# A change to a kernel

A Trainium2 kernel in raw Bass. Each change is traced through the code before it is run; then its result is given, and at the end why.

## The inputs

From the reference program:

~~~python
D_MODEL = 1024
BATCH = 1
SEQ = 512
DEPTH = 2
CHUNK = 64
N_A_LAYERS = DEPTH // 2
N_B_LAYERS = DEPTH - N_A_LAYERS
A_HEADS = 8
A_HEAD_K = 128
A_HEAD_V = 128
A_QK_WIDTH = A_HEADS * A_HEAD_K
A_V_WIDTH = A_HEADS * A_HEAD_V
A_CONV = 4
A_CONV_WIDTH = 2 * A_QK_WIDTH + A_V_WIDTH
A_IN_WIDTH = 2 * A_QK_WIDTH + 2 * A_V_WIDTH + 2 * A_HEADS
B_HEADS = 16
B_HEAD_DIM = 64
B_WIDTH = B_HEADS * B_HEAD_DIM
LEFT_CHUNKS = 8
BAND = (LEFT_CHUNKS + 1) * CHUNK
REL_CLIP = 256
FFN_DIM = 2816
FFN_CONV = 3
EPS = 1e-6
NEG_INF = -1e30
N_MIXERS = 2
N_A_LAYERS_2 = (DEPTH + 1) // 2
N_B_LAYERS_2 = DEPTH // 2
NORM_EPS = 1e-5
D_FF = 4 * D_MODEL
N_MOD = 6
S5_WIDTH = D_MODEL
S5_GROUP = 16
S5_GROUPS = S5_WIDTH // S5_GROUP
S5_STATE = 64
S5_CHUNK = 128
S5_DT_MIN = 0.001
S5_DT_MAX = 0.1
M2_D_INNER = 2 * D_MODEL
M2_HEADDIM = 64
M2_HEADS = M2_D_INNER // M2_HEADDIM
M2_GROUPS = 4
M2_HPG = M2_HEADS // M2_GROUPS
M2_STATE = 128
M2_CONV = 4
M2_CHUNK = 128
M2_DT_MIN = 0.001
def setup_inputs(seed=0):
    out = dict(first_inputs(seed))
    for name, value in second_inputs(seed + 1).items():
        if name != "x":
            out[name + "_2"] = value
    return out
def setup_inputs(seed=0):
    import zlib
    import numpy as np
    out = dict(_drawn_inputs(seed))
    spreads = {}
    factors = {'a_out_norm': 4.13,
     'kv_norm': 8.0,
     'b_norm': 8.0,
     'b_rel_bias': 5.776,
     'f_norm': 2.758,
     'f_conv_b': 5.638,
     'norm_mix_g_2': 2.798,
     's5_lambda_re_2': 64.0,
     's5_lambda_im_2': 50.52,
     's5_log_dt_2': 57.92,
     's5_b_re_2': 64.0,
     's5_b_im_2': 64.0,
     's5_c_re_2': 64.0,
     's5_c_im_2': 64.0,
     's5_b_glu_2': 8.0,
     'm2_conv_b_2': 8.0,
     'm2_d_2': 25.608,
     'm2_norm_g_2': 4.203}
    for name, (base, spread) in spreads.items():
        noise = np.random.default_rng([zlib.crc32(name.encode()), seed]).standard_normal(out[name].shape)
        drawn = base * np.exp(spread * noise) if base else spread * noise
        out[name] = jnp.asarray(drawn.astype(out[name].dtype))
    for name, factor in factors.items():
        out[name] = (out[name] * factor).astype(out[name].dtype)
    return out
~~~

## The kernel

This version passes the check below. Parts that the changes do not touch are left out, as marked.

~~~python
from contextlib import ExitStack
import numpy as np
import concourse.bass as bass
from concourse import mybir
F32 = mybir.dt.float32
F32R = mybir.dt.float32r
ALU = mybir.AluOpType
ACT = mybir.ActivationFunctionType
AX = mybir.AxisListType
P = 128
T = 512
TT = T // P
D = 1024
KD = D // P
SLOT = 2048
# ... lines 16 to 20 left out
F_START = (0, 8, 16)
BH = 16
BD = 64
# ... lines 24 to 35 left out
SLOTS = {}
# ... lines 37 to 42 left out
    SLOTS[_name] = TOTAL
# ... lines 44 to 56 left out
def ge(eng, sem, value):
    if isinstance(value, int) and value <= 0:
        return
    eng.wait_ge(sem, value)
def turns(eng, count, step, body, peel=False, start=0):
    if peel:
        body(start)
        start += step
    if start < count:
        if count - start == step:
            body(start)
        else:
            with eng.Fori(start // step, count // step) as i:
                body(i * step if step > 1 else i)
def ds(start, size):
    return slice(start, start + size) if isinstance(start, int) else bass.ds(start, size)
def build(nc, t, out):
    ctx = ExitStack()
    with ctx:
        def sb(name, shape, dt=F32):
            return ctx.enter_context(nc.sbuf_tensor(name, shape, dt))
        def sem(name):
            return ctx.enter_context(nc.semaphore(name))
        w_raw = [sb(f"w_raw{i}", [P, SLOT]) for i in range(2)]
        w_hi = [sb(f"w_hi{i}", [P, SLOT], F32R) for i in range(2)]
        w_lo = [sb(f"w_lo{i}", [P, SLOT], F32R) for i in range(2)]
# ... lines 83 to 85 left out
        ident = sb("ident", [P, P])
# ... lines 87 to 97 left out
        def at(name, kb, shape, dt=F32):
            size = 4 * int(np.prod(shape[1:]))
            assert kb * 1024 + size <= room, (name, kb, size, room)
            return nc.alloc_sbuf_tensor_at(name, shape, dt, offset=arena + int(kb * 1024))
        bank = [ctx.enter_context(nc.psum_tensor(f"bank{i}", [P, 512], F32)) for i in range(8)]
        def pcol(name, i=0):
            return par[:, PAR[name] + i:PAR[name] + i + 1] if isinstance(i, int) else par[:, bass.ds(i + PAR[name], 1)]
        raw_landed = [sem("raw_landed0"), sem("raw_landed1")]
        hi_done = sem("hi_done")
        lo_done = sem("lo_done")
        gemm_ready = sem("gemm_ready")
        bank_free = sem("bank_free")
# ... lines 110 to 112 left out
        x_hi = at("x_hi", 0, [P, KD, T], F32R)
        x_lo = at("x_lo", 16, [P, KD, T], F32R)
        sq = at("sq", 32, [P, 2, T])
        xt = at("xt", 36, [P, 2, T])
        def sp_slots(sp, base, count, load, peel=False):
            def body(i):
                for s in range(2):
                    ge(sp, lo_done, base + i + s - 1)
                    for dst, src in load(i + s, s):
                        sp.dma_start(dst, src).then_inc(raw_landed[s], 16)
            turns(sp, count, 2, body, peel)
        def sp_slot(sp, n, load):
            ge(sp, lo_done, n - 1)
            for dst, src in load:
                sp.dma_start(dst, src).then_inc(raw_landed[n % 2], 16)
        def halves(w, s, col, kt=KD, k0=0):
            hk = kt // 2
            raw = w_raw[s][:, 0:kt * 256].rearrange("p (k n) -> p k n", n=256)
            return [(raw[:, 0:hk, :], w[:, ds(k0, hk), ds(col, 256)]),
                    (raw[:, hk:kt, :], w[:, ds(k0 + hk, kt - hk), ds(col, 256)])]
# ... lines 133 to 135 left out
        def rows_k(w):
            return w.rearrange("(k p) n -> p k n", p=P)
        def landed(n):
            return n * 16 + 32
# ... lines 140 to 144 left out
        def split_hi(act, n, s, value):
            act.wait_ge(raw_landed[s], value)
            ge(act, gemm_ready, 2 * n - 2)
            act.activation(w_hi[s][:, :], w_raw[s][:, :], ACT.Copy).then_inc(hi_done, 1)
        def act_slots(act, name, evac, first=0, count=None, step=2, base=None, peel=False, evac_first=False):
            base = SLOTS[name] if base is None else base
            count = slot_count(name) if count is None else count
            def body(i, ahead=True):
                for s in range(step):
                    n = base + first + i + s
                    if evac_first:
                        evac(first + i + s, s)
                    if ahead or s < step - 2:
                        split_hi(act, n + 2, s % 2, landed(base + first + i + s - s % 2 + 2))
                    if not evac_first:
                        evac(first + i + s, s)
# ... lines 161 to 166 left out
            def body(i):
                for s in range(2):
                    n = first + i + s
                    pool.wait_ge(hi_done, n + 1)
                    ge(pool, gemm_ready, 2 * n - 2)
                    for part in (slice(0, SLOT // 2), slice(SLOT // 2, SLOT)):
                        op = pool.tensor_tensor(w_lo[s][:, part], w_raw[s][:, part], w_hi[s][:, part].bitcast(F32),
                                                ALU.subtract)
                    op.then_inc(lo_done, 1)
# ... lines 176 to 179 left out
        def three(pe, dst, hi_l, lo_l, hi_r, lo_r, start, stop):
            pe.matmul(dst, hi_l, hi_r, start=start, stop=False)
            pe.matmul(dst, hi_l, lo_r, start=False, stop=False)
            return pe.matmul(dst, lo_l, hi_r, start=False, stop=stop)
        def first_turn(pe, base, rhs_hi, rhs_lo, ready, kt=KD, ready_hi=None, before=None):
            pe_slot_start(pe, base)
            for k in range(kt):
# ... lines 187 to 195 left out
                for o in range(2):
                    mm = pe.matmul(bank[o][:, :], w_hi[0][:, cols[o]], rhs_lo[:, k, :], start=False, stop=(k == kt - 1))
                    if k == kt - 1:
                        mm.then_inc(gemm_ready, 1)
            slot_body(pe, base + 1, rhs_hi, rhs_lo, kt, (1,))(0)
        def projection(pe, name, rhs_hi, rhs_lo, ready, kt=KD, count=None, base=None, ready_hi=None, before=None):
            base = SLOTS[name] if base is None else base
            first_turn(pe, base, rhs_hi, rhs_lo, ready, kt, ready_hi, before)
            turns(pe, slot_count(name) if count is None else count, 2, slot_body(pe, base, rhs_hi, rhs_lo, kt), start=2)
        def normed(lots):
            return lambda k: (n_lo, KD * lots + k + 1)
        def normed_hi(lots):
            return lambda k: (n_hi, KD * lots + k + 1)
        def slot_body(pe, base, rhs_hi, rhs_lo, kt=KD, parities=(0, 1)):
            def body(i):
                for s in parities:
                    pe_slot_start(pe, base + i + (s - parities[0]))
                    for o in range(2):
                        for k in range(kt):
                            c = slice(k * 256 + o * P, k * 256 + o * P + P)
                            mm = three(pe, bank[2 * s + o][:, :], w_hi[s][:, c], w_lo[s][:, c],
                                       rhs_hi[:, k, :], rhs_lo[:, k, :], k == 0, k == kt - 1)
                        mm.then_inc(gemm_ready, 1)
            return body
        def slot_half(pe, s, o, rhs_hi, rhs_lo, kt=KD):
# ... lines 221 to 224 left out
            mm.then_inc(gemm_ready, 1)
        n_sq, n_acc, n_ss, n_std, n_rcp, n_bc = (sem("n_" + n) for n in "sq acc ss std rcp bc".split())
        n_xt, n_hi, n_lo = sem("n_xt"), sem("n_hi"), sem("n_lo")
        hn_sq, hn_ss, hn_std, hn_rcp, hn_bc, hn_hi, hn_lo = (sem("hn_" + n) for n in "sq ss std rcp bc hi lo".split())
# ... lines 229 to 237 left out
        def square(dve, c, k, o, sqs, sem_h, value):
# ... lines 239 to 242 left out
            if isinstance(k, int) and k == KD - 1:
# ... lines 244 to 258 left out
                mm = pe.matmul(bank[4][:, j:j + 1], sqs[0][:, 1, j * P:j * P + P], ones[:, 0:1], start=False, stop=(j == TT - 1))
            mm.then_inc(n_ss, 1)
        def norm_spread_pe(pe, c):
            pe.wait_ge(n_rcp, c + 1)
            for j in range(TT):
# ... lines 264 to 277 stand in the diff
                           scale=1.0 / D).then_inc(n_std, 1)
            if split:
                norm_hi(act, lots, slot, shift)
        def norm_root(dve, c):
# ... lines 282 to 298 stand in the diff
                    dve.wait_ge(n_lo, KD * lots + k - 1)
                dve.scalar_tensor_tensor(xt[:, k % 2, :], h[:, k, :], g(k), RSTD, ALU.mult, ALU.mult).then_inc(n_xt, 1)
                if k >= 1:
                    low(k - 1)
            low(KD - 1)
        def add_h(dve, base, i, s, c, sqs):
            for o in range(2):
                n = 2 * (base + i) + o + 1
                dve.wait_ge(gemm_ready, n)
                hk = h[:, ds(i * 2 + o, 1), :]
                dve.tensor_tensor(hk, bank[2 * s + o][:, :], hk, ALU.add).then_inc(bank_free, 1)
                if c is not None:
                    square(dve, c, i * 2 + o, o, sqs, bank_free, n)
        x_tok = at("x_tok", 40, [P, TT, D])
        x_t, h_in = sem("x_t"), sem("h_in")
        def load_sp(sp):
            sp.dma_start(ident[:, :], t["ident"]).then_inc(const_in, 16)
# ... lines 316 to 333 left out
        def load_act(act):
            act.wait_ge(ones_set, 4)
            act.wait_ge(x_in, 16)
            for c in range(TT):
                act.activation(x_sq[:, c, :], x_tok[:, c, :], ACT.Square, accum_out=ncol[:, 0, c:c + 1]).then_inc(n_acc, 1)
            act.wait_ge(n_acc, TT)
            act.activation(ncol[:, 1, :], ncol[:, 0, :], ACT.Sqrt, bias=eps_col[:, 0:1], scale=1.0 / D).then_inc(n_std, 1)
# ... lines 341 to 450 left out
        def a_in_act(act):
            def split(n):
                split_hi(act, n, n % 2, landed(n - n % 2))
            def taps(pos):
                for o in range(2):
                    act.wait_ge(gemm_ready, 2 * pos + o + 1)
                    act.activation(qkv(a_tile(pos) + o), bank[2 * (pos % 2) + o][:, :], ACT.Copy,
                                   scale=pcol("a_conv", 3 * 24 + a_tile(pos) + o)).then_inc(tap_first, 1)
# ... lines 459 to 689 left out
        def head_sums_pe(pe, count, base, sums, per_row=1, first=0, some=None):
# ... lines 691 to 701 left out
        def head_spread_pe(pe, count, nth, used, per=1):
# ... lines 703 to 831 left out
        def then32_pe(pe, e):
            b_v, b_u = (bank[6], bank[7]) if e == 0 else (bank[4], bank[5])
# ... lines 834 to 843 left out
        def then32_dve(dve, e):
            b_v, b_u = (bank[6], bank[7]) if e == 0 else (bank[4], bank[5])
# ... lines 846 to 1055 left out
            def body(i):
                for s in range(2):
                    add_h(dve, base, i + s, s, c, SQ_B)
# ... lines 1059 to 1071 left out
        ADA_FFN = (((0, 1, 1, 2, 1, 2, 1, 2), (2, 2, 2, 2)), ((1, 2, 1, 2, 1, 2, 1, 2), (2, 2, 2, 2)), ((2, 2, 2, 2, 1, 1), (0, 0, 0, 0)))
        ADA_MLP = 2
        def ada_start(c, part, i):
            before = [ADA_FFN[d][p] for d in range(3) for p in range(2) if (d, p) < (c, part)]
# ... lines 1076 to 1101 left out
        def ffn_pe(pe, f, lots):
            for c in range(3):
# ... lines 1104 to 1129 left out
                projection(pe, f"f{f}_dn{c}", act_hi, act_lo,
                           lambda k: (f_lo, 22 * f + F_START[c] + k + 1), F_CHUNKS[c],
                           ready_hi=lambda k: (f_hi, 22 * f + F_START[c] + k + 1))
# ... lines 1133 to 1152 left out
        def ffn_act(act, f, lots):
            if f == 0:
                act.activation(cond[:, :], par[:, PAR["cond"]:PAR["cond"] + 8], ACT.Silu).then_inc(cond_in, 1)
            for c in range(3):
                base = SLOTS[f"f{f}_up{c}"]
                tile0 = 22 * f + F_START[c]
                def up(i, s):
# ... lines 1160 to 1162 left out
                    act.activation(y_gate[:, s, :], bank[2 * s][:, :], ACT.Identity, bias=pcol("f_conv_b", i + (44 * f + F_START[c])),
                                   scale=pcol("f_conv", i + (3 * 44 * f + 88 + F_START[c]))).then_inc(f_g, 1)
                    act.wait_ge(gemm_ready, 2 * n + 2)
                    act.activation(y_val[:, s, :], bank[2 * s + 1][:, :], ACT.Identity,
                                   bias=pcol("f_conv_b", i + (44 * f + 22 + F_START[c])),
                                   scale=pcol("f_conv", i + (3 * 44 * f + 88 + 22 + F_START[c]))).then_inc(f_v, 1)
# ... lines 1169 to 1199 left out
        def ffn_dve(dve, f, c_norm):
# ... lines 1201 to 1208 left out
            for c in range(3):
                base = SLOTS[f"f{f}_up{c}"]
                tile0 = 22 * f + F_START[c]
                def up(i):
                    for s in range(2):
                        j = i + (tile0 + s)
                        ada(c, 0, i + s)
                        for o, y, first, col in ((0, y_gate, f_g, 0), (1, y_val, f_v, 22)):
                            dve.wait_ge(first, j + 1)
                            for d in (1, 2):
                                if d == 2:
                                    dve.wait_ge(f_tap, 2 * j + o + 1)
                                dve.scalar_tensor_tensor(
                                    y[:, s, d:T], bank[2 * s + o][:, 0:T - d],
                                    pcol("f_conv", i + (3 * 44 * f + 44 * (2 - d) + col + F_START[c] + s)), y[:, s, d:T],
                                    ALU.mult, ALU.add).then_inc(f_tap if d == 1 else bank_free, 1)
                        dve.wait_ge(f_silu, j + 1)
                        dve.wait_ge(bank_free, 2 * (base + i + s) + 2)
                        dve.tensor_tensor(y_gate[:, s, :], y_gate[:, s, :], y_val[:, s, :], ALU.mult).then_inc(f_a, 1)
                        dve.wait_ge(f_hi, j + 1)
                        dve.tensor_tensor(act_lo[:, ds(i + s, 1), :], y_gate[:, s, :],
                                          act_hi[:, ds(i + s, 1), :].bitcast(F32), ALU.subtract).then_inc(f_lo, 1)
# ... lines 1231 to 1250 left out
            dve.scalar_tensor_tensor(gain[:, f, 0:8], mod[:, f, 8:16], 1.0, par[:, PAR["mix_g"] + 8 * f:PAR["mix_g"] + 8 * f + 8],
                                     ALU.add, ALU.mult).then_inc(mod_done, 1)
            dve.scalar_tensor_tensor(gain[:, f, 8:16], mod[:, f, 32:40], 1.0, par[:, PAR["mlp_g"] + 8 * f:PAR["mlp_g"] + 8 * f + 8],
                                     ALU.add, ALU.mult).then_inc(mod_done, 1)
        qT = at("qT", 40, [P, KD, T])
# ... lines 1256 to 1276 stand in the diff
                    sp.wait_ge(at_sb, 8 * (j // 2 - 1))
                sp.dma_start(strip[j % 4][:, :], t["strips"][j]).then_inc(at_strip[j // 2 % 2], 16)
        def strip_pool(pool, first, end):
            for j in range(first, end):
                pool.wait_ge(at_strip[j // 2 % 2], 32 * (j // 4) + 32)
                pool.memset(strip[j % 4][0:64, 448:512], NEG).then_inc(at_mask, 1)
        def v_pe(pe):
            def body(i):
                for s in range(2):
                    pe_slot_start(pe, SLOTS["b_v"] + i + s)
                    for o in range(2):
                        for c in (2 * o, 2 * o + 1):
                            tc = slice(c * P, c * P + P)
                            for k in range(KD):
                                wc = slice(k * 256, k * 256 + 256)
                                mm = three(pe, bank[2 * s + o][:, (c % 2) * 256:(c % 2) * 256 + 256], x_hi[:, k, tc], x_lo[:, k, tc],
# ... lines 1293 to 1303 stand in the diff
                    act.activation(kT[:, ds(2 * i + o, 1), :], bank[2 * s + o][:, :], ACT.Copy).then_inc(bank_free, 1)
            def v_out(i, s):
                for o in range(2):
                    act.wait_ge(gemm_ready, 2 * (SLOTS["b_v"] + i) + o + 1)
# ... lines 1308 to 1430 stand in the diff
            squares_start(dve, c_next, SQ_B)
            for k in range(KD):
                dve.scalar_tensor_tensor(h[:, k, :], h[:, k, :], pcol("final_norm", k), RSTD, ALU.mult, ALU.mult).then_inc(mid_done, 1)
                if k:
                    add_square(dve, c_next, k - 1, (k - 1) % 2, SQ_B)
# ... lines 1436 to 1449 left out
        s_tmp = [at(f"s_tmp{i}", at_kb, [P, 9, 64]) for i, at_kb in enumerate((32, 34.25, 128.25, 130.5))]
# ... lines 1451 to 1472 left out
        (s_dve, s_act, b_dve, b_pe, b_ev, s_tab, s_out, s_pe, s_st, s_yh, s_lo) = (
            sem(n) for n in "s_dve s_act b_dve b_pe b_ev s_tab s_out s_pe s_st s_yh s_lo".split())
        b_sto, s_put, s_get, s_wl, s_vl = ([sem(f"{n}{i}") for i in range(2)] for n in ("b_sto", "s_put", "s_get", "s_wl", "s_vl"))
# ... lines 1476 to 1489 left out
        def s_par_act(act):
            act.wait_ge(g_dve, 6)
            act.activation(sc(DT), par[:, PAR["log_dt"]:PAR["log_dt"] + 32], ACT.Exp).then_inc(s_act, 1)
            act.wait_ge(s_dve, 1)
            act.activation(sc(RR), sc(RA), ACT.Exp).then_inc(s_act, 1)
# ... lines 1495 to 1705 left out
        S_TABLES = 48 * 4 + 32
# ... lines 1707 to 1801 left out
        def s_y_pe(pe, j):
# ... lines 1803 to 1810 left out
            def dst(k, g):
# ... lines 1812 to 1899 left out
            def split(n):
                split_hi(act, n, n % 2, landed(n - n % 2))
# ... lines 1902 to 1986 left out
            def body(i):
                for s in range(2):
                    dve.wait_ge(g_sig, i + s + 1)
                    dve.wait_ge(gemm_ready, 2 * (SLOTS["s_glu"] + i + s) + 2)
                    dve.scalar_tensor_tensor(glu[:, 2 + s, :], bank[2 * s + 1][:, :], pcol("s5_b_glu", i + s), glu[:, s, :],
                                             ALU.add, ALU.mult).then_inc(bank_free, 2)
                    dve.wait_ge(bank_free, 2 * (SLOTS["s_glu"] + i + s) + 2)
                    hk = token_order(h[:, ds(i + s, 1), :], False)
                    dve.scalar_tensor_tensor(hk, token_order(glu[:, 2 + s, :], True), modc(0, 16 + i + s), hk, ALU.mult, ALU.add).then_inc(g_h, 1)
                    square(dve, c, i + s, s, SQ_B, g_h, i + s + 1)
# ... lines 1997 to 2155 left out
        def m_in_act(act):
# ... lines 2157 to 2160 left out
            def conv(i, s):
                for o in range(2):
                    j = 2 * i + o
                    act.wait_ge(gemm_ready, 2 * (base + i) + o + 1)
                    act.activation(xb(j), bank[2 * s + o][:, :], ACT.Identity, bias=pcol("m_conv_b", j),
                                   scale=pcol("m_conv", j + 3 * 24)).then_inc(tap_first, 1)
# ... lines 2167 to 2240 left out
        X_BANK, C_BANK, Y_BANK, N_BANK, S_BANK = bank[2], (bank[3], bank[7]), bank[4], bank[5], bank[6]
# ... lines 2242 to 2275 left out
        def ssd_pe(pe):
# ... lines 2277 to 2302 left out
            def main(v):
# ... lines 2304 to 2309 left out
                for j in range(8):
                    dst = Y_BANK[64 * (j % 2):64 * (j % 2) + 64, (j // 2) * P:(j // 2) * P + P]
# ... lines 2312 to 2502 left out
        def gnorm_pool(pool):
            def low(first, count):
                for j in range(first, first + count):
                    pool.wait_ge(hn_hi, 8 + j + 1)
                    pool.tensor_tensor(y_lo[:, j, :], xbc[:, j, :], y_hi[:, j, :].bitcast(F32), ALU.subtract).then_inc(hn_lo, 1)
# ... lines 2508 to 2512 left out
        def m_out_pe(pe):
# ... lines 2514 to 2526 left out
            def body(i, skip=0):
                for s4 in range(skip, 4):
                    n, s, pair = base + i + s4, s4 % 2, s4 // 2
# ... lines 2530 to 2557 left out
        def m_out_dve(dve, c):
            base = SLOTS["m_out"]
            squares_start(dve, c, SQ_B)
            def body(i):
                for pair in range(2):
                    for o in range(2):
                        dve.wait_ge(gemm_ready, 2 * (base + i + 2 * pair + 1) + o + 1)
                        hk = h[:, ds(i + (2 * pair + o), 1), :]
                        dve.scalar_tensor_tensor(hk, bank[2 * pair + o][:, :], modc(1, 16 + i + (2 * pair + o)), hk,
                                                 ALU.mult, ALU.add).then_inc(bank_free, 2)
                        square(dve, c, i + (2 * pair + o), o, SQ_B, bank_free, i * 2 + 2 * (base + 2 * pair + o + 1))
# ... lines 2569 to 2575 left out
        def end_pe(pe, c, lots):
            def turn(k):
                pe.wait_ge(n_xt, KD * lots + k + 1)
                if k == 3:
                    pe.wait_ge(bank_free, 2 * TOTAL)
# ... lines 2581 to 2590 left out
        def end_scale_act(act):
            for k in range(KD):
                act.wait_ge(bank_free, 2 * TOTAL - KD + k + 1)
                act.activation(hg[:, k, :], h[:, k, :], ACT.Copy, scale=pcol("final_g", k)).then_inc(n_xt, 1)
# ... lines 2595 to 2601 left out
        def end_dve(dve, c):
            dve.wait_ge(n_std, c + 1)
            dve.reciprocal(ncol[:, 2, :], ncol[:, 1, :]).then_inc(n_rcp, 1)
# ... lines 2605 to 2610 left out
        def end_sp(sp):
            dst = out.rearrange("b (c p) d -> p (b c) d", p=P)
            for e in range(2):
                by_a = sum(k < 4 * e + 4 for k in by_act)
                sp.wait_ge(h_in, KD + 4 * e + 4 - by_a)
                sp.wait_ge(out_act, by_a)
                sp.dma_start(dst[:, :, e * 512:e * 512 + 512], o_tok[:, :, e * 512:e * 512 + 512]).then_inc(stored, 16)
            sp.wait_ge(stored, 32)
        block = ctx.enter_context(nc.Block())
        @block.sync
        def _(sp):
            load_sp(sp)
# ... lines 2623 to 2632 stand in the diff
            m_in_sp(sp)
            ssd_sp(sp)
            m_out_sp(sp)
            mlp_sp(sp, 1)
            end_sp(sp)
        @block.gpsimd
        def _(pool):
            done = [0]
            def upto(name, more=2):
                n = min(SLOTS[name] + more, TOTAL)
                pool_slots(pool, done[0], n - done[0])
                done[0] = n
            pool_slots(pool, 0, 10)
            below_pool(pool)
            done[0] = 10
            upto("a_out")
# ... lines 2649 to 2657 stand in the diff
            done[0] = SLOTS["m_out"] + 2
            pool_slots(pool, done[0], TOTAL - done[0])
        @block.scalar
        def _(act):
# ... lines 2662 to 2664 left out
            across_act(act)
            onorm_act(act)
            act_slots(act, "a_out", no_read)
            norm_act(act, 1, 0, 1, slot=SLOTS["f0_up0"])
# ... lines 2669 to 2677 stand in the diff
            ffn_act(act, 1, 5)
            norm_act(act, 4, 0, split=False)
            mid_act(act, 5)
            norm_act(act, 5, 1, 5, shift=lambda k: mod[:, 0, k:k + 1], slot=SLOTS["s_in"])
            s5_act(act)
            glu_act(act)
            norm_act(act, 6, 1, 6, shift=lambda k: mod[:, 0, 24 + k:25 + k], slot=SLOTS["p0"])
            mlp_act(act, 0)
            norm_act(act, 7, 1, 7, shift=lambda k: mod[:, 1, k:k + 1], slot=SLOTS["m_in"])
# ... lines 2687 to 2689 left out
            act_slots(act, "m_out", no_read)
            norm_act(act, 8, 1, 8, shift=lambda k: mod[:, 1, 24 + k:25 + k], slot=SLOTS["p1"])
            mlp_act(act, 1)
            end_scale_act(act)
            norm_act(act, 9, 1, split=False)
            end_act(act, 9)
        @block.tensor
        def _(pe):
# ... lines 2698 to 2701 left out
            pairs_pe(pe)
            across_pe(pe)
            onorm_pe(pe)
            a_out_pe(pe)
# ... lines 2706 to 2713 stand in the diff
            norm_pe(pe, 4, SQ_X)
            norm_pe(pe, 5, SQ_B)
            s5_pe(pe, 5)
            glu_pe(pe)
# ... lines 2718 to 2727 left out
        def _(dve):
            load_dve(dve)
            norm_dve(dve, 0, 0, lambda k: pcol("a_norm", k))
# ... lines 2731 to 2736 left out
            norm_dve(dve, 1, 1, lambda k: pcol("f_norm", k), slot=SLOTS["f0_up0"])
            s_par_dve(dve)
            ffn_dve(dve, 0, 2)
            for q in range(2):
# ... lines 2741 to 2747 stand in the diff
            ffn_dve(dve, 1, 4)
            mid_dve(dve, 4, 5)
            norm_dve(dve, 5, 5, lambda k: gainc(0, k), shift=lambda k: mod[:, 0, k:k + 1], slot=SLOTS["s_in"])
            s5_dve(dve)
            s_rest_dve(dve)
            glu_dve(dve, 6)
            norm_dve(dve, 6, 6, lambda k: gainc(0, 8 + k), shift=lambda k: mod[:, 0, 24 + k:25 + k], slot=SLOTS["p0"])
            mlp_dve(dve, 0, 7)
            norm_dve(dve, 7, 7, lambda k: gainc(1, k), shift=lambda k: mod[:, 1, k:k + 1], slot=SLOTS["m_in"])
# ... lines 2757 to 2759 left out
            norm_dve(dve, 8, 8, lambda k: gainc(1, 8 + k), shift=lambda k: mod[:, 1, 24 + k:25 + k], slot=SLOTS["p1"])
            mlp_dve(dve, 1, 9)
            end_dve(dve, 9)
def lay_out(inp):
# ... lines 2764 to 2767 left out
    parts = {
        "a_norm": cols(a("a_norm")), "kv_norm": cols(a("kv_norm")), "b_norm": cols(a("b_norm")),
# ... lines 2770 to 2819 left out
~~~

## The check

Each version is built for the chip and then run in the instruction-level simulator with its race detector on. The run must end, and the outputs must be finite and agree with the reference within bounds. A version can fail by a data race, a semaphore race, a deadlock, NaN or inf, wrong values, a read of memory that it has not written, or a refusal by the build. The simulator fills memory that was never written with NaN and refuses most reads of bytes that still belong to an earlier tile. The race detector takes semaphore waits and drains, with what follows from them, as order. Queue order serves between TensorE's matmuls and transposes, except in the row-tile case below; on another engine it does not order a compute instruction's write after an earlier compute instruction's read, whatever the distance. It also counts as data races, when nothing orders them, two engines on one PSUM bank and 32-partition quadrant, reads included; two matmuls from different row tiles of one tiling mode into one bank and quadrant; and two Pool instructions in which different Q7 cores both read or both write the same 16 partitions, the cores being counted from each operand's start partition. A wait on an engine's compute instruction covers its earlier compute instructions. Most reads of SBUF or PSUM bytes last written under another tensor's name are refused, padding included.

## Change 1, to the kernel above

~~~diff
--- before.py
+++ after.py
@@ -264,14 +264,15 @@
                 mm = pe.matmul(bank[5][:, j * P:j * P + P], ncol[:, 2, j:j + 1].to_broadcast([P, P]), ident[:, :],
                                start=True, stop=True)
             mm.then_inc(n_bc, 1)
-        def norm_hi(act, lots, slot, shift=None):
+        def norm_hi(act, lots, slot, shift=None, ks=range(KD), dst=None):
+            dst = x_hi if dst is None else dst
             ge(act, gemm_ready, 2 * slot)
-            for k in range(KD):
+            for k in ks:
                 act.wait_ge(n_xt, KD * lots + k + 1)
                 if shift is None:
-                    act.activation(x_hi[:, k, :], xt[:, k % 2, :], ACT.Copy).then_inc(n_hi, 1)
+                    act.activation(dst[:, k, :], xt[:, k % 2, :], ACT.Copy).then_inc(n_hi, 1)
                 else:
-                    act.activation(x_hi[:, k, :], xt[:, k % 2, :], ACT.Identity, bias=shift(k)).then_inc(n_hi, 1)
+                    act.activation(dst[:, k, :], xt[:, k % 2, :], ACT.Identity, bias=shift(k)).then_inc(n_hi, 1)
         def norm_act(act, c, eps, lots=0, shift=None, split=True, slot=0):
             act.wait_ge(n_ss, c)
             act.activation(ncol[:, 1, :], bank[4][:, 0:TT], ACT.Sqrt, bias=eps_col[:, eps:eps + 1],
@@ -282,17 +283,18 @@
             dve.wait_ge(n_std, c + 1)
             dve.reciprocal(ncol[:, 2, :], ncol[:, 1, :]).then_inc(n_rcp, 1)
             dve.wait_ge(n_bc, c + 1)
-        def norm_dve(dve, c, lots, g, shift=None, slot=0, root=True):
+        def norm_dve(dve, c, lots, g, shift=None, slot=0, root=True, dst=None):
+            d_hi, d_lo = (x_hi, x_lo) if dst is None else dst
             if root:
                 norm_root(dve, c)
             ge(dve, gemm_ready, 2 * slot)
             def low(k):
                 dve.wait_ge(n_hi, KD * lots + k + 1)
                 if shift is None:
-                    dve.tensor_tensor(x_lo[:, k, :], xt[:, k % 2, :], x_hi[:, k, :].bitcast(F32),
+                    dve.tensor_tensor(d_lo[:, k, :], xt[:, k % 2, :], d_hi[:, k, :].bitcast(F32),
                                       ALU.subtract).then_inc(n_lo, 1)
                 else:
-                    dve.scalar_tensor_tensor(x_lo[:, k, :], xt[:, k % 2, :], shift(k), x_hi[:, k, :].bitcast(F32),
+                    dve.scalar_tensor_tensor(d_lo[:, k, :], xt[:, k % 2, :], shift(k), d_hi[:, k, :].bitcast(F32),
                                              ALU.add, ALU.subtract).then_inc(n_lo, 1)
             for k in range(KD):
                 if k >= 2:
@@ -1256,21 +1258,49 @@
         kT = at("kT", 56, [P, KD, T])
         v_tok = at("v_tok", 72, [P, TT, D])
         strip = [at(f"strip{i}", at_kb, [P, T]) for i, at_kb in enumerate((88, 90, 126, 128))]
-        prob = [at(f"prob{i}", at_kb, [P, T]) for i, at_kb in enumerate((92, 94, 102, 104, 106, 108, 110, 112))]
-        sbank = [bank[i] for i in (0, 1, 6, 7)]
-        probT = [at(f"probT{i}", at_kb, [P, TT, P]) for i, at_kb in enumerate((96, 98, 114, 116))]
-        acol = at("acol", 100, [P, 3, 8])
-        (at_mask, at_s, at_sb, at_m, at_e, at_rs, at_pn, at_t, at_tc, at_o, at_hi, at_lo) = (
-            sem(n) for n in "at_mask at_s at_sb at_m at_e at_rs at_pn at_t at_tc at_o at_hi at_lo".split())
+        xq_hi = at("xq_hi", 92, [P, KD, T], F32R)
+        xq_lo = at("xq_lo", 108, [P, KD, T], F32R)
+        prob = [at(f"prob{i}", 2 * i, [P, T]) for i in range(8)]
+        probT = [at(f"probT{i}", 16 + 2 * i, [P, TT, P]) for i in range(6)]
+        acol = at("acol", 28, [P, 3, 8])
+        o_hi = at("o_hi", 40, [P, KD, T], F32R)
+        o_lo = at("o_lo", 56, [P, KD, T], F32R)
+        sbank = [bank[i] for i in (2, 3, 6)]
+        tbank = [bank[i] for i in (7, 5)]
+        (at_mask, at_s, at_sb, at_m, at_e, at_rs, at_pn, at_t, at_tc, at_td, at_o, at_hi, at_lo) = (
+            sem(n) for n in "at_mask at_s at_sb at_m at_e at_rs at_pn at_t at_tc at_td at_o at_hi at_lo".split())
         at_strip = [sem(f"at_strip{i}") for i in range(2)]
-        def kvq_sp(sp):
-            wkv, wq = rows_k(t["w_kv"]), rows_k(t["b_w_q"][0])
+        UNITS, DUOS, PAIRS = 64, 32, 8
+        BQ, BO = SLOTS["b_q"], SLOTS["b_out"]
+        QH = 2 * KD
+        def unit_of(u):
+            return 2 * (u // 8) + u % 2, u % 8 // 2
+        def width(u):
+            return P * (unit_of(u)[1] + 1)
+        def on_dve(u):
+            return u % 8 == 6
+        def copied(eng, u):
+            same = sum(1 for v in range(u + 1) if on_dve(v) == on_dve(u))
+            eng.wait_ge(at_td if on_dve(u) else at_tc, same)
+        def kv_sp(sp):
+            wkv = rows_k(t["w_kv"])
             sp_slots(sp, SLOTS["b_k"], 8, lambda i, s: halves(wkv, s, i * 256))
+        def attn_sp(sp):
+            wq, wo = rows_k(t["b_w_q"][0]), rows_k(t["b_w_out"][0])
             sp.wait_ge(b_dve, 16)
             for q in range(2):
                 sp.wait_ge(b_sto[q], 48 * 4)
             strip_sp(sp, 0, 4)
-            sp_slots(sp, SLOTS["b_q"], 4, lambda i, s: halves(wq, s, i * 256))
+            sp_slots(sp, BQ, 4, lambda i, s: halves(wq, s, i * 256))
+            def out_load(i):
+                sp_slot(sp, BO + i, halves(wo, i % 2, i * 256))
+            out_load(0)
+            strip_sp(sp, 4, 10)
+            out_load(1)
+            strip_sp(sp, 10, 14)
+            out_load(2)
+            strip_sp(sp, 14, BH)
+            out_load(3)
         def strip_sp(sp, first, end):
             for j in range(first, end):
                 if j >= 4 and j % 2 == 0:
@@ -1293,11 +1323,10 @@
                                            w_hi[s][:, wc], w_lo[s][:, wc], k == 0, k == KD - 1)
                         mm.then_inc(gemm_ready, 1)
             turns(pe, 4, 2, body)
-        def kvq_pe(pe, lots):
+        def kv_pe(pe, lots):
             projection(pe, "b_k", x_hi, x_lo, normed(lots), ready_hi=normed_hi(lots))
             v_pe(pe)
-            projection(pe, "b_q", x_hi, x_lo, normed(lots + 1), ready_hi=normed_hi(lots + 1))
-        def kv_act(act):
+        def kv_act(act, lots):
             def k_out(i, s):
                 for o in range(2):
                     act.wait_ge(gemm_ready, 2 * (SLOTS["b_k"] + i) + o + 1)
@@ -1308,123 +1337,220 @@
                     act.activation(v_tok[:, 2 * o:2 * o + 2, ds(i * 256, 256)],
                                    bank[2 * s + o][:, :].rearrange("p (c n) -> p c n", c=2), ACT.Copy).then_inc(bank_free, 1)
             act_slots(act, "b_k", k_out, evac_first=True)
-            act_slots(act, "b_v", v_out, evac_first=True)
-        def q_act(act):
-            def q_out(i, s):
-                for o in range(2):
-                    act.wait_ge(gemm_ready, 2 * (SLOTS["b_q"] + i) + o + 1)
-                    act.activation(qT[:, ds(2 * i + o, 1), :], bank[2 * s + o][:, :], ACT.Copy,
-                                   scale=-float(BD) ** -0.5).then_inc(bank_free, 1)
-            act_slots(act, "b_q", q_out)
-        def unit_of(u):
-            return 2 * (u // 8) + u % 2, u % 8 // 2
-        def attn_scores_pe(pe, n):
-            for u in range(4 * n, 4 * n + 4):
+            act_slots(act, "b_v", v_out, count=2, evac_first=True)
+            norm_hi(act, lots, 0, ks=range(0, 4), dst=xq_hi)
+            v_out(2, 0)
+            attn_split_act(act, BQ)
+            norm_hi(act, lots, 0, ks=range(4, KD), dst=xq_hi)
+            v_out(3, 1)
+            attn_split_act(act, BQ + 1)
+        def attn_split_act(act, n):
+            split_hi(act, n, n % 2, landed(n - n % 2))
+        def q_part_pe(pe, m, lots):
+            h, k = m // KD, m % KD
+            n, o = BQ + h // 2, h % 2
+            s = n % 2
+            if k == 0:
+                if o == 0:
+                    pe.wait_ge(lo_done, n + 1)
+                pe.wait_ge(bank_free, 2 * n - 3 + o if h < 2 else 2 * n - 1 + o)
+            if h == 0:
+                pe.wait_ge(*normed(lots)(k))
+            c = slice(k * 256 + o * P, k * 256 + o * P + P)
+            mm = three(pe, bank[o][:, :], w_hi[s][:, c], w_lo[s][:, c], xq_hi[:, k, :], xq_lo[:, k, :], k == 0, k == KD - 1)
+            if k == KD - 1:
+                mm.then_inc(gemm_ready, 1)
+        def out_part_pe(pe, i, k):
+            n = BO + i
+            s = n % 2
+            if k == 0:
+                pe.wait_ge(lo_done, n + 1)
+            pe.wait_ge(at_hi, k + 1)
+            pe.wait_ge(at_lo, k + 1)
+            for o in range(2):
+                if k == 0 and i == 0:
+                    pe.wait_ge(bank_free, 2 * n - 1 + o)
+                if k == 0 and i == 1 and o == 0:
+                    pe.wait_ge(at_sb, UNITS)
+                c = slice(k * 256 + o * P, k * 256 + o * P + P)
+                mm = three(pe, bank[2 * s + o][:, :], w_hi[s][:, c], w_lo[s][:, c], o_hi[:, k, :], o_lo[:, k, :], k == 0, k == KD - 1)
+                if k == KD - 1:
+                    mm.then_inc(gemm_ready, 1)
+        def attn_scores_pe(pe, d):
+            if d % 4 == 0:
+                pe.wait_ge(bank_free, 2 * BQ + d // 4 + 1)
+            for u in (2 * d, 2 * d + 1):
                 j, it = unit_of(u)
                 r = slice(64 * (j % 2), 64 * (j % 2) + 64)
-                ge(pe, at_sb, u - 3)
-                pe.matmul(sbank[u % 4][:, 0:P * (it + 1)], qT[r, j // 2, it * P:it * P + P], kT[r, j // 2, 0:P * (it + 1)],
+                ge(pe, at_sb, u - 2)
+                pe.matmul(sbank[u % 3][:, 0:width(u)], qT[r, j // 2, it * P:it * P + P], kT[r, j // 2, 0:width(u)],
                           start=True, stop=True).then_inc(at_s, 1)
-        def attn_turn_pe(pe, n):
-            for u in range(4 * n, 4 * n + 4):
-                it = unit_of(u)[1]
+        def attn_turn_pe(pe, d):
+            for u in (2 * d, 2 * d + 1):
                 pe.wait_ge(at_pn, u + 1)
-                ge(pe, at_tc, u - 1)
-                for c in range(it + 1):
-                    mm = pe.transpose(bank[2 + u % 2][:, c * P:c * P + P], prob[u % 8][:, c * P:c * P + P], ident[:, :])
+                if u >= 2:
+                    copied(pe, u - 2)
+                for c in range(unit_of(u)[1] + 1):
+                    mm = pe.transpose(tbank[u % 2][:, c * P:c * P + P], prob[u % 8][:, c * P:c * P + P], ident[:, :])
                 mm.then_inc(at_t, 1)
-        def attn_values_pe(pe, n):
-            if n % 2 == 0:
-                ge(pe, at_lo, n // 2 - 1)
-            for u in (4 * n, 4 * n + 2):
-                pair, it = u // 8, unit_of(u)[1]
-                pe.wait_ge(at_tc, u + 2)
-                for c in range(it + 1):
-                    for b in range(2):
-                        mm = pe.matmul(bank[4 + pair % 2][64 * b:64 * b + 64, it * P:it * P + P],
-                                       v_tok[:, c, (2 * pair + b) * BD:(2 * pair + b) * BD + BD],
-                                       probT[(u + b) % 4][:, c, :], start=(c == 0), stop=(c == it))
-                        if c == it:
-                            mm.then_inc(at_o, 1)
-        def attn_pe(pe):
-            pe.wait_ge(bank_free, 2 * SLOTS["b_out"])
+        def attn_values_pe(pe, d):
+            pair, it = d // 4, d % 4
+            u = 2 * d
+            if it == 0:
+                ge(pe, at_lo, pair)
+            copied(pe, u)
+            copied(pe, u + 1)
+            for c in range(it + 1):
+                for b in range(2):
+                    mm = pe.matmul(bank[4][64 * b:64 * b + 64, it * P:it * P + P],
+                                   v_tok[:, c, (2 * pair + b) * BD:(2 * pair + b) * BD + BD],
+                                   probT[(u + b) % 6][:, c, :], start=(c == 0), stop=(c == it))
+                    if c == it:
+                        mm.then_inc(at_o, 1)
+        def attn_step_values(pe, d):
+            if d >= 3 and (d - 3) % 4:
+                if (d - 3) % 4 == 1:
+                    attn_values_pe(pe, d - 4)
+                attn_values_pe(pe, d - 3)
+        def attn_pe(pe, lots):
+            for m in range(QH):
+                q_part_pe(pe, m, lots)
+            pe.wait_ge(bank_free, 2 * BQ)
             attn_scores_pe(pe, 0)
-            for n in range(16):
-                if n < 15:
-                    attn_scores_pe(pe, n + 1)
-                if n:
-                    attn_values_pe(pe, n - 1)
-                attn_turn_pe(pe, n)
+            part = [QH]
+            def q_part():
+                if part[0] < 4 * QH:
+                    q_part_pe(pe, part[0], lots)
+                    part[0] += 1
+            q_part()
+            q_part()
+            for d in range(DUOS):
+                if d + 1 < DUOS:
+                    attn_scores_pe(pe, d + 1)
+                q_part()
+                if d >= 2:
+                    attn_turn_pe(pe, d - 2)
+                q_part()
+                if 24 <= d < 30:
+                    out_part_pe(pe, 0, d - 24)
+                attn_step_values(pe, d)
         def attn_act(act):
-            def tcopy(u, k):
-                n = P * (k % 8 // 2 + 1)
+            def exponent(u):
+                k, n = u % 8, width(u)
+                act.wait_ge(at_m, u + 1)
+                act.activation(prob[k][:, 0:n], prob[k][:, 0:n], ACT.Exp, bias=acol[:, 0, k:k + 1], scale=-1.0,
+                               accum_out=acol[:, 1, k:k + 1]).then_inc(at_e, 1)
+            def turned_copy(u):
+                if on_dve(u):
+                    return
                 act.wait_ge(at_t, u + 1)
-                ge(act, at_o, u - 3)
-                act.activation(probT[k % 4][:, :, :].rearrange("p c i -> p (c i)")[:, 0:n], bank[2 + k % 2][:, 0:n],
+                ge(act, at_o, u - 5)
+                act.activation(probT[u % 6][:, :, :].rearrange("p c i -> p (c i)")[:, 0:width(u)], tbank[u % 2][:, 0:width(u)],
                                ACT.Copy).then_inc(at_tc, 1)
-            def high(pair, b):
+            def high(pair):
                 act.wait_ge(at_o, 8 * pair + 8)
-                act.activation(x_hi[:, ds(pair, 1), :], bank[4 + b][:, :], ACT.Copy).then_inc(at_hi, 1)
-            def body(m):
-                for k in range(16):
-                    u = 8 * m + k
-                    n = P * (k % 8 // 2 + 1)
-                    act.wait_ge(at_m, u + 1)
-                    act.activation(prob[k % 8][:, 0:n], prob[k % 8][:, 0:n], ACT.Exp, bias=acol[:, 0, k % 8:k % 8 + 1], scale=-1.0,
-                                   accum_out=acol[:, 1, k % 8:k % 8 + 1]).then_inc(at_e, 1)
-                    if k >= 4 or not isinstance(m, int):
-                        tcopy(u - 4, (k - 4) % 16)
-                    if k in (6, 14) and not (k == 6 and isinstance(m, int)):
-                        high(m + (k == 14) - 1, 1 if k == 6 else 0)
-            turns(act, KD, 2, body, peel=True)
-            for u in range(60, 64):
-                tcopy(u, u % 16)
-            high(7, 1)
+                act.activation(o_hi[:, pair, :], bank[4][:, :], ACT.Copy).then_inc(at_hi, 1)
+            splits = {9: BQ + 3, 17: BO, 25: BO + 1}
+            attn_split_act(act, BQ + 2)
+            for d in range(DUOS + 2):
+                if d < DUOS:
+                    exponent(2 * d)
+                    exponent(2 * d + 1)
+                if d >= 2:
+                    turned_copy(2 * d - 4)
+                    turned_copy(2 * d - 3)
+                if d >= 7 and d % 4 == 3:
+                    high(d // 4 - 1)
+                if d in splits:
+                    attn_split_act(act, splits[d])
+            high(PAIRS - 1)
+        def lo_part_pool(pool, n, j):
+            s, part = n % 2, slice(j * SLOT // 4, (j + 1) * SLOT // 4)
+            if j == 0:
+                pool.wait_ge(hi_done, n + 1)
+                ge(pool, gemm_ready, 2 * n - 2)
+            op = pool.tensor_tensor(w_lo[s][:, part], w_raw[s][:, part], w_hi[s][:, part].bitcast(F32), ALU.subtract)
+            if j == 3:
+                op.then_inc(lo_done, 1)
+        def attn_pool(pool):
+            strip_pool(pool, 0, 4)
+            parts = {first + j: (n, j) for first, n in ((0, BQ + 2), (10, BQ + 3), (18, BO), (26, BO + 1)) for j in range(4)}
+            for d in range(DUOS):
+                for u in (2 * d, 2 * d + 1):
+                    pool.wait_ge(at_rs, d + 1)
+                    pool.tensor_scalar(prob[u % 8][:, 0:width(u)], prob[u % 8][:, 0:width(u)], acol[:, 2, u % 8:u % 8 + 1], None,
+                                       ALU.mult).then_inc(at_pn, 1)
+                if d in parts:
+                    lo_part_pool(pool, *parts[d])
+                if d % 4 == 2 and 4 <= d // 4 * 2 + 4 < BH:
+                    strip_pool(pool, d // 4 * 2 + 4, d // 4 * 2 + 6)
         def attn_dve(dve):
-            def reciprocal(u, k):
-                dve.wait_ge(at_e, u + 1)
-                dve.reciprocal(acol[:, 2, k % 8:k % 8 + 1], acol[:, 1, k % 8:k % 8 + 1]).then_inc(at_rs, 1)
-            def normalize(u, k):
-                n = P * (k % 8 // 2 + 1)
-                dve.wait_ge(at_rs, u + 1)
-                dve.tensor_scalar(prob[k % 8][:, 0:n], prob[k % 8][:, 0:n], acol[:, 2, k % 8:k % 8 + 1], None,
-                                  ALU.mult).then_inc(at_pn, 1)
-            def low(pair, b):
+            def q_out(h):
+                dve.wait_ge(gemm_ready, 2 * BQ + h + 1)
+                dve.tensor_scalar(qT[:, h, :], bank[h % 2][:, :], -float(BD) ** -0.5, None, ALU.mult).then_inc(bank_free, 1)
+            def scored(u):
+                k, n = u % 8, width(u)
+                dve.wait_ge(at_s, u + 1)
+                if k < 2:
+                    dve.wait_ge(at_mask, unit_of(u)[0] + 1)
+                ge(dve, at_t, u - 7)
+                dve.tensor_tensor(prob[k][:, 0:n], sbank[u % 3][:, 0:n], strip[unit_of(u)[0] % 4][:, T - n:T],
+                                  ALU.subtract).then_inc(at_sb, 1)
+            def least(u):
+                k, n = u % 8, width(u)
+                dve.wait_ge(at_sb, u + 1)
+                dve.tensor_reduce(acol[:, 0, k:k + 1], prob[k][:, 0:n], AX.X, ALU.min).then_inc(at_m, 1)
+            def reciprocal(d):
+                k = 2 * d % 8
+                dve.wait_ge(at_e, 2 * d + 2)
+                dve.reciprocal(acol[:, 2, k:k + 2], acol[:, 1, k:k + 2]).then_inc(at_rs, 1)
+            def turned_copy(u):
+                if not on_dve(u):
+                    return
+                dve.wait_ge(at_t, u + 1)
+                ge(dve, at_o, u - 5)
+                dve.tensor_copy(probT[u % 6][:, :, :].rearrange("p c i -> p (c i)")[:, 0:width(u)],
+                                tbank[u % 2][:, 0:width(u)]).then_inc(at_td, 1)
+            def low(pair):
                 dve.wait_ge(at_hi, pair + 1)
-                dve.tensor_tensor(x_lo[:, ds(pair, 1), :], bank[4 + b][:, :], x_hi[:, ds(pair, 1), :].bitcast(F32),
-                                  ALU.subtract).then_inc(at_lo, 1)
-            def body(m):
-                for k in range(16):
-                    u = 8 * m + k
-                    n = P * (k % 8 // 2 + 1)
-                    dve.wait_ge(at_s, u + 1)
-                    if k % 8 < 2:
-                        dve.wait_ge(at_mask, 2 * m + 2 * (k // 8) + k % 2 + 1)
-                    if k >= 8 or not isinstance(m, int):
-                        dve.wait_ge(at_t, u - 7)
-                    dve.tensor_tensor(prob[k % 8][:, 0:n], sbank[k % 4][:, 0:n], strip[2 * (k // 8) + k % 2][:, T - n:T],
-                                      ALU.subtract).then_inc(at_sb, 1)
-                    if k >= 2 or not isinstance(m, int):
-                        normalize(u - 2, (k - 2) % 16)
-                    dve.wait_ge(at_sb, u + 1)
-                    dve.tensor_reduce(acol[:, 0, k % 8:k % 8 + 1], prob[k % 8][:, 0:n], AX.X, ALU.min).then_inc(at_m, 1)
-                    if k or not isinstance(m, int):
-                        reciprocal(u - 1, (k - 1) % 16)
-                    if k in (7, 15) and not (k == 7 and isinstance(m, int)):
-                        low(m + (k == 15) - 1, 1 if k == 7 else 0)
-            dve.wait_ge(b_sto[0], S_TABLES)
-            turns(dve, KD, 2, body, peel=True)
-            normalize(62, 14)
-            reciprocal(63, 15)
-            normalize(63, 15)
-            low(7, 1)
-        def b_out_sp(sp):
-            w = rows_k(t["b_w_out"][0])
-            sp_slots(sp, SLOTS["b_out"], 4, lambda i, s: halves(w, s, i * 256))
+                dve.tensor_tensor(o_lo[:, pair, :], bank[4][:, :], o_hi[:, pair, :].bitcast(F32), ALU.subtract).then_inc(at_lo, 1)
+            dve.wait_ge(bank_free, 2 * BQ)
+            q_out(0)
+            q_out(1)
+            for d in range(DUOS):
+                scored(2 * d)
+                if d >= 3:
+                    turned_copy(2 * d - 6)
+                if d >= 8 and d % 4 == 0:
+                    low(d // 4 - 2)
+                least(2 * d)
+                scored(2 * d + 1)
+                if d >= 1:
+                    reciprocal(d - 1)
+                least(2 * d + 1)
+                if d >= 5 and d % 4 == 1 and d // 4 + 1 < PAIRS:
+                    q_out(d // 4 + 1)
+            reciprocal(DUOS - 1)
+            low(PAIRS - 2)
+            turned_copy(2 * DUOS - 2)
+            low(PAIRS - 1)
         def b_out_pe(pe):
-            pe.wait_ge(at_sb, 64)
-            projection(pe, "b_out", x_hi, x_lo, lambda k: (at_lo, k + 1), ready_hi=lambda k: (at_hi, k + 1),
-                       before=lambda k: attn_values_pe(pe, 15) if k == 2 else None)
+            out_part_pe(pe, 0, 6)
+            attn_turn_pe(pe, 30)
+            out_part_pe(pe, 1, 0)
+            out_part_pe(pe, 1, 1)
+            attn_step_values(pe, 32)
+            attn_turn_pe(pe, 31)
+            out_part_pe(pe, 1, 2)
+            out_part_pe(pe, 1, 3)
+            attn_step_values(pe, 33)
+            out_part_pe(pe, 1, 4)
+            attn_step_values(pe, 34)
+            out_part_pe(pe, 1, 5)
+            out_part_pe(pe, 1, 6)
+            out_part_pe(pe, 0, 7)
+            out_part_pe(pe, 1, 7)
+            turns(pe, 4, 2, slot_body(pe, BO, o_hi, o_lo), start=2)
         mid_done = sem("mid_done")
         def mid_dve(dve, c, c_next):
             norm_root(dve, c)
@@ -2623,10 +2749,9 @@
             a_in_sp(sp)
             a_out_sp(sp)
             ffn_sp(sp, 0)
-            kvq_sp(sp)
+            kv_sp(sp)
             s_tables_sp(sp)
-            b_out_sp(sp)
-            strip_sp(sp, 4, BH)
+            attn_sp(sp)
             ffn_sp(sp, 1)
             s5_sp(sp)
             mlp_sp(sp, 0)
@@ -2649,9 +2774,8 @@
             pairs_pool(pool)
             onorm_pool(pool)
             upto("b_q")
-            strip_pool(pool, 0, 4)
-            upto("b_out")
-            strip_pool(pool, 4, BH)
+            attn_pool(pool)
+            done[0] = SLOTS["b_out"] + 2
             upto("m_in", M_XBC + 2)
             ssd_pool(pool)
             gnorm_pool(pool)
@@ -2669,9 +2793,7 @@
             s_par_act(act)
             ffn_act(act, 0, 2)
             norm_act(act, 2, 0, 2, slot=SLOTS["b_k"])
-            kv_act(act)
-            norm_hi(act, 3, SLOTS["b_q"])
-            q_act(act)
+            kv_act(act, 3)
             attn_act(act)
             act_slots(act, "b_out", no_read)
             norm_act(act, 3, 0, 4, slot=SLOTS["f1_up0"])
@@ -2706,8 +2828,8 @@
             norm_pe(pe, 1, SQ_B)
             ffn_pe(pe, 0, 1)
             norm_pe(pe, 2, SQ_X)
-            kvq_pe(pe, 2)
-            attn_pe(pe)
+            kv_pe(pe, 2)
+            attn_pe(pe, 3)
             b_out_pe(pe)
             norm_pe(pe, 3, SQ_B)
             ffn_pe(pe, 1, 4)
@@ -2741,7 +2863,8 @@
                 dve.wait_ge(b_sto[q], 48 * 4)
             norm_dve(dve, 2, 2, lambda k: pcol("kv_norm", k), slot=SLOTS["b_k"])
             s_tables_dve(dve)
-            norm_dve(dve, 2, 3, lambda k: pcol("b_norm", k), root=False, slot=SLOTS["b_q"])
+            dve.wait_ge(b_sto[0], S_TABLES)
+            norm_dve(dve, 2, 3, lambda k: pcol("b_norm", k), root=False, dst=(xq_hi, xq_lo))
             attn_dve(dve)
             add_h_slots(dve, SLOTS["b_out"], 3)
             norm_dve(dve, 3, 4, lambda k: pcol("f_norm", 8 + k), slot=SLOTS["f1_up0"])
~~~

### Trace

1. Hunks in order.
 - `norm_hi` gains `ks` and `dst`, and `norm_dve` gains `dst`, so the second norm can write `xq_hi`/`xq_lo`.
 - The layout puts `xq_hi` at 92 KiB, `xq_lo` at 108, `prob` at 0..16, `probT` at 16..28 and `acol` at 28. `o_hi` and `o_lo` sit at 40 and 56, over `qT` and `kT`.
 - Banks: q uses 0/1, scores 2/3/6, transposes 7/5, values 4, out 0..3. `at_td` is a new semaphore.
 - `kv_sp` and `attn_sp` interleave weight slots with strips.
 - `kv_act` splits BQ and BQ+1 between the norm halves. The PE gets `q_part_pe`, `out_part_pe` and duo steps.
 - ACT and DVE loops are rewritten. `attn_pool` does normalising, quarter splits and strip masks. The engine blocks call the new functions.

2. Space and aliases. `[P, KD, T]` takes 16 KiB, so `xq_hi` is 92..108 and `xq_lo` 108..124. Strips are at 88, 90, 126 and 128. No address exceeds those used before. `o_hi[:, pair]` replaces `qT[:, pair]` after `act.wait_ge(at_o, 8 * pair + 8)`. The values of a pair follow all its scores on the PE, and `kT[:, pair]` is read only by that pair. `prob` covers `x_hi`, whose last readers are the `b_v` matmuls. DVE waits `bank_free, 2 * BQ`, which ACT reaches only after the last `b_v` `gemm_ready`. Closed.

3. Could `xq` overwrite table staging? `dve.wait_ge(b_sto[0], S_TABLES)` now precedes the norm, and ACT writes `xq_hi` only after `n_xt`. The staging addresses are in left-out lines; nothing printed shows a conflict.

4. q accumulation on banks 0/1. For h=0 the wait is `bank_free` 2BQ-3, the count after slot BQ-2, o=0, which used bank 0. For h=1 it is 2BQ-2, bank 1. For h=2 it is 2BQ+1, `q_out(0)`. For h=7 it is 2(BQ+3)-1+1 = 2BQ+6, `q_out(5)`. ACT makes the increments up to 2BQ. DVE waits for 2BQ before making its own, so no other increments can meet these values.

5. When do the q parts finish? 16 run before the loop, 2 more follow, and each duo adds 2: part 63 falls at d=22. `out_part_pe(0, 0)` runs at d=24 and waits `bank_free` 2BO-1 and 2BO, which are `q_out(6)` and `q_out(7)`. DVE issues `q_out(7)` at d=25; that needs scores of duo 25, issued by the PE at d=24 ahead of the out part. It holds.

6. Score and transpose buffers. `sbank[u % 3]` waits `at_sb` u-2, which is unit u-3. `tbank[u % 2]` waits `copied(u - 2)`. `probT[u % 6]` waits `at_o` u-5. `prob[u % 8]` waits `at_t` u-7. Values of duo j run at step j+3, or j+4 when j%4 is 0. `turn(d-2)` at step d needs values up to duo d-6, issued by step d-2. These close.

7. ACT start. Slot BQ+2 is split before the loop; it needs its load, which needs `lo_done` BQ+1, and `gemm_ready` 2BQ+2, from h=1. Both come from work already issued. `hi_done` reaches BQ+3.

8. Pool against SP. Pool enters `attn_pool` after `upto("b_q")`, which splits slots through BQ+1, so `lo_done` is BQ+2. `strip_pool(pool, 0, 4)` needs 32 on each `at_strip`, given by `strip_sp(sp, 0, 4)`. SP's `sp_slots(sp, BQ, 4, ...)` then waits in turn for `lo_done` BQ-1, BQ, BQ+1 and BQ+2, all reached.

9. SP continues with `out_load(0)`, which is `sp_slot(sp, BO + 0, ...)`. Its first line is `ge(sp, lo_done, n - 1)`. With four q slots, BO = BQ+4, so the wait is for BQ+3. That count means slot BQ+2 has been fully split by Pool. Only afterwards does SP reach `strip_sp(sp, 4, 10)`.

10. Where does Pool complete BQ+2? `parts` maps d=0,1,2,3 to (BQ+2, 0..3), and `if j == 3: op.then_inc(lo_done, 1)` makes the increment at d=3.
 - d=0: two normalisations, quarter 0.
 - d=1: two normalisations, quarter 1.
 - d=2: two normalisations, quarter 2, then the test `d % 4 == 2 and 4 <= d // 4 * 2 + 4 < BH`. This is 2 == 2 and 4 <= 4 < 16, so `strip_pool(pool, 4, 6)` runs.

11. For j=4 that call waits `at_strip[0]` for 32*(4//4)+32 = 64. Strips 0 and 1 supply 32. The other 32 come from strips 4 and 5, whose DMAs stand behind `out_load(0)` on SP.

12. Can another path break the circle? Pool at d=2 waits for strips 4 and 5. SP waits for `lo_done` BQ+3 before issuing them. Pool gives BQ+3 at d=3, after d=2. `lo_done` is incremented only by Pool's slot splits in the printed lines, and `at_strip` only by `strip_sp`. Both waits stand in program order on their engines, so the circle is closed on every schedule.

13. Is d=2 reached? Pool d=2 needs `at_rs` 3, that is `reciprocal(2)` in DVE iteration 3. This needs scores of duo 3 (PE d=2), exponents of duo 2, and masks for pair 0 only. PE d=2 runs `turn(0)` after `at_pn` 2. Nothing there needs strip 4. Later masks would not suffer: at d=6 strip 6 follows strip 4 on SP with no weight load between. The failure lies at this first mask.

14. The rest of the system then stops. DVE `scored(8)` waits `at_mask` 5, which Pool never gives, and the PE waits on `at_sb` and `at_pn`. The tail order in `b_out_pe` is never reached.

15. Weighing: bank and buffer handovers up to Pool d=2 are covered by steps 2 to 7, with unseen staging addresses the only remainder. The SP/Pool circle is certain. The forecast is a deadlock, with SP in `out_load(0)` and Pool in `strip_pool(pool, 4, 6)`.

Verdict before the run: it deadlocks (chance of passing: 3 in 100).

### Result

The version deadlocked.

~~~text
DeadlockException: Deadlock detected!
simulate(): machine quiescent with 17 timeline(s) still parked — deadlock:
  core 0 I-1671: parked on SemWait { wait: SyncWait { sync_type: semaphore, id: 201, ant_name: Some("at_strip0"), wait_mode: sem_ge_imm, wait_value: Some(64), wait_reg: None }, receive_overhead_ns: 35 }
  core 0 I-19094: parked on SemWait { wait: SyncWait { sync_type: semaphore, id: 195, ant_name: Some("at_t"), wait_mode: sem_ge_imm, wait_value: Some(7), wait_reg: None }, receive_overhead_ns: 11 }
  core 0 I-3116: parked on SemWait { wait: SyncWait { sync_type: semaphore, id: 195, ant_name: Some("at_t"), wait_mode: sem_ge_imm, wait_value: Some(8), wait_reg: None }, receive_overhead_ns: 4 }
[cut]
~~~

## Trying a fix

Steps 9 to 12 found it: I-1671, parked on at_strip0 at 64, fits Pool's strip_pool(pool, 4, 6), while SP's out_load(0) needs lo_done BQ+3 from Pool's d=3. Strips 4 and 5 must be issued before that load. The message is cut after three waits.

~~~diff
--- before.py
+++ after.py
@@ -1295,6 +1295,7 @@
             def out_load(i):
                 sp_slot(sp, BO + i, halves(wo, i % 2, i * 256))
+            strip_sp(sp, 4, 6)
             out_load(0)
-            strip_sp(sp, 4, 10)
+            strip_sp(sp, 6, 10)
             out_load(1)
             strip_sp(sp, 10, 14)
~~~

Strips 4 and 5 now need only at_sb 8, from DVE iteration 3, which needs nothing of Pool after d=1. Pool then passes d=2 and gives BQ+3 at d=3. The later loads fit: out_load(1) follows d=13 and precedes the mask at d=14; out_load(2) follows d=21 and precedes d=22. The tail's waits also close. The remaining risk is a hidden race around the staging addresses in left-out lines. Chance of passing: 82 in 100.

The patched version passed the check.

The run confirms that the circle is gone and that no second fault shows (the patched version was not run on a chip). The patch cures it and adds no wait to `out_load(0)`: its `lo_done` count already implies `at_sb` 8. The cause's "must be issued before that load" is too strong: testing `d % 4 == 3` in Pool would put each mask call behind the last quarter that the load ahead of its strips waits for, and would also break the circle (not run).

## Why change 1 failed

Each engine meets its waits in program order, as the code shows. Before the change, both engines kept one order: SP ran `b_out_sp` ahead of `strip_sp(sp, 4, BH)`, and Pool ran `upto("b_out")` ahead of `strip_pool(pool, 4, BH)`. A chip would hang too, since unsatisfiable semaphore waits are a hang cause in the Trainium skill's page on debugging hangs (not run).

The trace in hindsight. The forecast was right, by the true cause; steps 9 to 12 decided it.

Step 14 is false: "DVE `scored(8)` waits `at_mask` 5". Unit 8 is head 2, so the wait is for 3, already met by the four masks of `strip_pool(pool, 0, 4)`; `at_mask` 5 belongs to `scored(16)`. Its "the PE waits on `at_sb` and `at_pn`" is wrong in the `at_sb` half: the PE passes the scores of duo 6 and stops in `attn_turn_pe` at `at_pn` 7.

Step 1 is wrong in two details that do not touch the forecast. In `kv_act` only the split of BQ stands between the norm halves; `attn_split_act(act, BQ + 1)` follows the second half. `kv_sp` loads no strips; only `attn_sp` mixes them with weight slots.

Step 3 rested on left-out staging lines. The patched version settles that doubt under the check, and with it the handovers of steps 4 to 7.

To carry over. When a change reorders waits or increments on an engine, list the waits and increments of every engine involved in program order, and check that no wait needs, directly or through other engines, an increment that stands behind it, starting with the first trip.
